# A change to a kernel

A Trainium2 kernel in raw Bass. Each change is traced through the code before it is run; then its result is given, and at the end why.

## The inputs

From the reference program:

~~~python
D_MODEL = 1024
BATCH = 1
SEQ = 256
DEPTH = 1
GRID_W = 64
CTX_LEN = 256
D_MIX = D_MODEL
D_FOURIER = D_MIX // 4
FOURIER_GROUPS = 4
D_FG = D_FOURIER // FOURIER_GROUPS
HEAD_DIM = 64
NA_HEADS = (D_MIX // 2) // HEAD_DIM
D_NA = NA_HEADS * HEAD_DIM
D_CONV = D_MIX - D_FOURIER - D_NA
CONV_WIDTH = 3
D_IN_PROJ = D_FOURIER + 3 * D_NA + 3 * D_CONV
NA_KH = 8
NA_KW = 16
NA_QB = 16
NA_KB = 32
N_GROUPS = 4
EXPERTS_PER_GROUP = 8
N_EXPERTS = N_GROUPS * EXPERTS_PER_GROUP
TOP_K = 2
D_EXPERT = 512
EPS = 1e-6
NEG_INF = -1e30
DEPTH_2 = 4
N_HEADS = D_MODEL // HEAD_DIM
SWA_KV_HEADS = max(1, N_HEADS // 8)
N_MIXERS = 3
SB_BLOCK = 128
MOBA_BLOCK = 256
MOBA_TOPK = 3
MOBA_QCHUNK = 16
SWA_WINDOW = 128
ROPE_THETA = 10000.0
D_FF = -(-8 * D_MODEL // (3 * 256)) * 256
_drawn_inputs = setup_inputs
def setup_inputs(seed=0):
    out = dict(first_inputs(seed))
    for name, value in second_inputs(seed + 1).items():
        if name != "x":
            out[name + "_2"] = value
    return out
def setup_inputs(seed=0):
    import zlib
    import numpy as np
    out = dict(_drawn_inputs(seed))
    spreads = {}
    factors = {'norm2': 2.68,
     'rpb': 8.0,
     'b_rg': 8.0,
     'b_re': 5.396,
     'norm_gain_2': 4.065,
     'moba_qk_gain_2': 8.0,
     'swa_qk_gain_2': 8.0,
     'swa_sinks_2': 200.0}
    for name, (base, spread) in spreads.items():
        noise = np.random.default_rng([zlib.crc32(name.encode()), seed]).standard_normal(out[name].shape)
        drawn = base * np.exp(spread * noise) if base else spread * noise
        out[name] = __import__('jax').numpy.asarray(drawn.astype(out[name].dtype))
    for name, factor in factors.items():
        out[name] = (out[name] * factor).astype(out[name].dtype)
    return out
~~~

## The kernel

This version passes the check below. Parts that the changes do not touch are left out, as marked.

~~~python
from contextlib import ExitStack
import numpy as np
import concourse.bass as bass
from concourse import mybir
F32 = mybir.dt.float32
F32R = mybir.dt.float32r
ALU = mybir.AluOpType
ACT = mybir.ActivationFunctionType
AX = mybir.AxisListType
P = 128
D = 1024
KT = D // P
T = 256
# ... lines 14 to 27 left out
FT = DFF // P
GU = FT // 2
MODS = 6 * KT
RING = 3
SLOT = 4096
# ... lines 33 to 57 left out
PHASES = (
    [("ada_head", N_HEAD - 1, SLOT), ("mix", 2, SLOT), ("na", 3 * NA_PAIRS, SLOT), ("out_0", 2, SLOT), ("moe", 3 * E // 2, SLOT)]
    + [ph for i in range(LAYERS) for ph in
       (*((("kv", 1, 3 * KT * P), ("qs", 2, SLOT)) if KINDS[i] == "swa" else ((f"v_{i}", 2, SLOT), (f"qk_{i}", PAIRS // 2, SLOT))),
        (f"out_{i + 1}", 2, SLOT), (f"gu_{i}", GU, SLOT), (f"down_{i}", KT, FT * P))]
)
FIRST = {}
_at = 0
for _name, _n, _ in PHASES:
    FIRST[_name] = _at
    _at += _n
def build(nc, ins, out):
    layers = range(LAYERS)
    ctx = ExitStack()
    with ctx:
        offset = {}
        def sb(name, shape):
            offset[name] = -(-nc.sbuf_base // 32) * 32
            return ctx.enter_context(nc.sbuf_tensor(name, shape, F32))
        def as_parts(name, shape):
            return nc.alloc_sbuf_tensor_at(name + "_parts", shape, F32R, offset=offset[name])
        def sem(name):
            return ctx.enter_context(nc.semaphore(name))
# ... lines 81 to 86 left out
        xsq = sb("xsq", [P, KT, T])
        xn = sb("xn", [P, KT, T])
        hT = sb("hT", [P, KT, T])
# ... lines 90 to 92 left out
        gact = [sb(f"gact{s}", [P, 2, T]) for s in range(RING)]
# ... lines 94 to 113 left out
        bank = [ctx.enter_context(nc.psum_tensor(f"bank{i}", [P, 512], F32)) for i in range(8)]
# ... lines 115 to 136 left out
        def split_views(ring, xsq, xn, hT, mixT, work, qk, qn, qr, vv):
            v = {"xsq": xsq, "hT": hT}
            v["whi"] = [(xn if f < 2 else mixT)[:, 4 * (f % 2):4 * (f % 2) + 4, :].rearrange("p a (b n) -> p (a b) n", n=P) for f in range(4)]
            v["whd"] = [b[:, 0:P * (hi - lo)] for b, lo, hi in zip(
                (flat(mixT)[:, 0:4 * T], flat(mixT)[:, 4 * T:], flat(vv), flat(work)[:, FT * T:]), parts, parts[1:])]
            v["hid_hi"] = [b[:, :].rearrange("p (t n) -> p t n", t=2) for b in (qk, qn, qr)] + [
                b[:, 2 * c:2 * c + 2, :] for b in (xn, hT) for c in range(4)]
            v["hid"] = flat(work)[:, 0:FT * T].rearrange("p (f t) -> p f t", f=FT)
            v["w_gu"] = lambda n, f: ring[n % RING][:, :].rearrange("p (k n) -> p k n", k=KT)[:, :, f * P:(f + 1) * P]
            v["w_piece"] = lambda n, f: ring[n % RING][:, f * KT * P:(f + 1) * KT * P]
            v["w_down"] = lambda n, f: ring[n % RING][:, parts[f] * P:parts[f + 1] * P]
            return v
        full = split_views(ring, xsq, xn, hT, mixT, work, qk, qn, qr, vv)
        part = split_views([as_parts(f"ring{s}", [P, SLOT]) for s in range(RING)],
# ... lines 151 to 156 stand in the diff
                    nc.alloc_sbuf_tensor_at("w_out_hi1", [P, KT, P], F32R, offset=offset["gact0"])]
        w_out_hi = [t[:, :, :] for t in w_out_hi] + part["whi"][0:2]
        piece_hi = [w_out_hi[1], w_out_hi[0], nc.alloc_sbuf_tensor_at("piece_hi2", [P, KT, P], F32R, offset=offset["qn"])[:, :, :]]
        piece_hi = [b.rearrange("p k n -> p (k n)") for b in piece_hi]
        vv_all = flat(xn).rearrange("p (t d) -> p t d", t=TT)
        htok = flat(xn).rearrange("p (t d) -> p t d", t=TT)
        pos = logit[:, :, 0:E]
        xg = flat(xsq)[:, 0:KT * PACK * CAP].rearrange("p (k n) -> p k n", k=KT)
        pick = flat(mixT)[:, 0:TT * PACK * CAP].rearrange("p (t n) -> p t n", t=TT)
        spread = flat(mixT)[:, T:2 * T].rearrange("p (t n) -> p t n", t=TT)
# ... lines 167 to 177 left out
        landed = [sem(f"landed{s}") for s in range(RING)]
        used = [sem(f"used{s}") for s in range(RING)]
        loaded, const_loaded, rest_loaded, ctx_loaded, x_loaded, bias_loaded, side_loaded, head_loaded, head_used = (
            sem(n) for n in ("loaded", "const_loaded", "rest_loaded", "ctx_loaded", "x_loaded", "bias_loaded", "side_loaded", "head_loaded", "head_used"))
        sq_added = sem("sq_added")
        ms_ready, ms_two = (sem(n) for n in ("ms_ready", "ms_two"))
        side_landed = [sem(f"side_landed{c}") for c in range(3)]
        spare_landed, spare_used, comb_made = sem("spare_landed"), sem("spare_used"), sem("comb_made")
        ada_landed = [sem(f"ada_landed{s}") for s in range(3)]
        ada_used, ada_taken, mods_taken = sem("ada_used"), sem("ada_taken"), sem("mods_taken")
        halves_landed, halves_sum = sem("halves_landed"), sem("halves_sum")
        rows_ready, ada_cols, ada_sum = sem("rows_ready"), sem("ada_cols"), sem("ada_sum")
        silu_done, mods_step, mods_ready = (sem(n) for n in ("silu_done", "mods_step", "mods_ready"))
        sq_ready, ssq_done, ln_ms, rinv_ready, xn_ready, h_ready = (
            sem(n) for n in ("sq_ready", "ssq_done", "ln_ms", "rinv_ready", "xn_ready", "h_ready"))
        y_done, x_done = sem("y_done"), sem("x_done")
        pool_made = sem("pool_made")
        mix_proj, mix_dve, dft_pe, dft_act = (sem(n) for n in ("mix_proj", "mix_dve", "dft_pe", "dft_act"))
        na = {n: sem("na_" + n) for n in (
            "qk_proj", "qk_ready", "v_ready", "scores", "s_ready", "mx", "m_ready", "e_ready", "rs", "p_ready",
            "t_done", "pt_act", "pt_dve", "o_done", "o_ready", "ada_row", "ada_done", "ada_ready")}
        sk = {n: sem("sb_" + n) for n in (
            "qk_proj", "qk_ready", "v_ready", "scores", "zm_ready", "abs", "exp", "ln", "sp_ready", "suffix",
            "w_ready", "a_ready", "o_done", "o_ready")}
        sf = {n: sem("sf_" + n) for n in (
            "qk_proj", "squared", "ssum", "ln", "rinv", "qn_ready", "rope", "rot", "qr_ready", "v_ready", "scores",
            "s_ready", "mx", "m_ready", "sink_in", "e_ready", "rs", "p_ready", "t_done", "pt_act", "pt_dve",
            "o_done", "o_ready")}
        sw = {n: sem("sw_" + n) for n in ("k_proj", "squared", "sin_ready", "k_ready")}
        route_done, route_act, route_step, hot_ready, top_ready, sel_ready, ranked, win_ready = (
            sem(n) for n in ("route_done", "route_act", "route_step", "hot_ready", "top_ready", "sel_ready", "ranked", "win_ready"))
        tok_turned, tok_act, y_sum = (sem(n) for n in ("tok_turned", "tok_act", "y_sum"))
        comb_turned, comb_ready, comb_sel, comb_bc, moe_gu, moe_silu, moe_mul, moe_hid = (
            sem(n) for n in ("comb_turned", "comb_ready", "comb_sel", "comb_bc", "moe_gu", "moe_silu", "moe_mul", "moe_hid"))
        picked, gathered, x_packed, spread_ready, spread_turned, spread_taken, e_silu, e_hidden, e_turned, e_taken, y_taken, y_spread = (
            sem(n) for n in ("picked", "gathered", "x_packed", "spread_ready", "spread_turned", "spread_taken", "e_silu", "e_hidden",
                             "e_turned", "e_taken", "y_taken", "y_spread"))
# ... lines 215 to 221 stand in the diff
            return ring[n % RING]
        def split_count(i, step, down=False):
            return (GU + KT) * i + (GU if down else 0) + step
        def wait_chunk(eng, n, r=0):
            eng.wait_ge(landed[n % RING], 16 * (n // RING + 1) + 16 * r)
        def wait_used(eng, n, r=0):
            eng.wait_ge(used[n % RING], n // RING + 1 + r)
        def steps(eng, lo, hi, body):
            rounds = (hi - lo) // RING
            if rounds >= 2:
# ... lines 232 to 240 left out
        def moe_branches(eng, expert, packed, before=None, last=None, rest=None):
# ... lines 242 to 257 left out
        def wait_expert(eng, c, h, p):
            if h:
                eng.wait_ge(ada_used, SIDE + c + 1 + 3 * p)
            else:
                wait_used(eng, FIRST["moe"] + c, p)
# ... lines 263 to 267 left out
        k_raw = gact[1][:, :, :].rearrange("p a n -> p (a n)")
        kr = gact[0]
# ... lines 270 to 274 left out
        four_heads = (qk[:, :], gact[2][:, :, :].rearrange("p a n -> p (a n)"))
# ... lines 276 to 285 left out
        def group_of(i, part):
            return (0, 0, 1, 3)[part] if i == 0 else 4 * i + part
# ... lines 288 to 321 left out
        def piece_chunk(layer, p):
            return FIRST[f"v_{layer}"] + p // 4 if p < V_PIECES else FIRST[f"qk_{layer}"] + (p - V_PIECES) // 4
# ... lines 324 to 332 left out
        def _(sp):
# ... lines 334 to 340 left out
            for name, count, width in PHASES:
                n0 = FIRST[name]
                def load(step, r):
                    if n0 + step >= RING:
                        wait_used(sp, n0 + step - RING, r)
                    sp.dma_start(slot(n0 + step)[:, 0:width], ins[name][step + RING * r]).then_inc(landed[(n0 + step) % RING], 16)
                if name == "ada_head":
                    for step in range(count):
                        load(step, 0)
                        for dst, src, landed_in in between[step]:
                            sp.dma_start(dst, src).then_inc(landed_in, 16)
# ... lines 352 to 365 left out
                if name == "mix":
                    for dst, src, landed_in in behind:
                        sp.dma_start(dst, src).then_inc(landed_in, 16)
# ... lines 369 to 372 left out
        def _(pool):
            pool.wait_ge(bias_loaded, 16)
            pool.wait_ge(rest_loaded, 16)
            for c in range(TT * NA_HEADS):
                m = nc.gpsimd.tensor_tensor(b16[:, c, :], b16[:, c, :], cst("mask_na"), ALU.add)
# ... lines 378 to 385 left out
            wait_used(pool, FIRST["out_0"] - RING)
# ... lines 387 to 409 left out
        def _(pe):
            mm = nc.tensor.matmul
            def norm(e):
                b = norm_bank(e)
                for k in range(KT):
                    pe.wait_ge(sq_ready, tiles_before(e) + k + 1)
                    m = mm(b[:, 0:T], cst("ones"), xsq[:, k, :], start=k == 0, stop=k == KT - 1)
                m.then_inc(ssq_done, 1)
            def norm_of_sums(e):
                b = norm_bank(e)
                pe.wait_ge(sq_added, (KT - 2) * (e - 4))
                mm(b[:, 0:T], cst("ones"), xsq[:, 0, :], start=True, stop=False)
                pe.wait_ge(sq_ready, tiles_before(e) + KT)
                mm(b[:, 0:T], cst("ones"), xsq[:, KT - 1, :], start=False, stop=True).then_inc(ssq_done, 1)
            def norm_twice():
                pe.wait_ge(pool_made, 2)
                for k in range(KT):
                    pe.wait_ge(sq_ready, KT * 3 + k + 1)
                    a = mm(bank[3][:, 0:T], cst("ones"), xsq[:, k, :], start=k == 0, stop=k == KT - 1)
                    b = mm(bank[2][:, 0:T], norm_sq[:, k, :], xsq[:, k, :], start=k == 0, stop=k == KT - 1)
                a.then_inc(ssq_done, 1)
                b.then_inc(ssq_done, 1)
            def project(dst, w, lo, h, ready=None):
                for k in range(KT):
                    if ready is not None:
                        pe.wait_ge(h_ready, ready + k + 1)
                    m = mm(dst, w[:, k, lo:lo + P], h[:, k, :], start=k == 0, stop=k == KT - 1)
                return m
            def rows(dst, w, lo, n, h, t0=0, t1=TT, ready=None):
                for t in range(t0, t1):
                    for k in range(KT):
                        if ready is not None and t == t0:
                            pe.wait_ge(h_ready, ready + k + 1)
                        m = mm(dst[:, t, :], h[:, k, t * P:(t + 1) * P], w[:, k, lo:lo + n], start=k == 0, stop=k == KT - 1)
                return m
            def split_product(dst, w, x, start, stop, shared=False):
# ... lines 446 to 451 stand in the diff
                g = group_of(i, 3)
                for c in range(2):
                    n = FIRST[f"out_{i + 1}"] + c
                    for f in range(4):
                        if (c, f) == (1, 0):
                            pe.wait_ge(ada_taken, g + 1)
                        pe.wait_ge(attn_lo, out_splits(i) + 4 * c + f + 1)
                        for k in range(KT):
                            if (c, f, k) == (0, 0, KT - 1):
                                if last_output:
                                    last_output()
                                pe.wait_ge(o_low, PAIRS * (i + 1))
                            m = split_product(bank[(4 + 4 * c + f) % 8][:, 0:T], (w_out_hi[f][:, k, :], part["w_gu"](n, f)[:, k, :]),
# ... lines 465 to 468 left out
            def mix_out(d, k0, k1):
                n = FIRST["out_0"] + d // 4
# ... lines 471 to 487 left out
            def four_tiles(dst, c, w):
                for k in range(4):
                    for q in range(4):
                        kk = 4 * (q // 2) + k
                        m = mm(dst[32 * q:32 * q + 32, :], c[:, kk, :], w[:, kk, q % 2 * T:(q % 2 + 1) * T], start=k == 0, stop=k == 3)
                return m
            def ada(n, dst, r=0):
                wait_chunk(pe, n, r)
                four_tiles(dst, c_wide, chunk3(n, 512)).then_inc(used[n % RING], 1)
            def ada_columns(dst, row, c):
                out4 = dst.rearrange("p (h f c) -> p f h c", h=2, f=2)
# ... lines 499 to 501 left out
            def sum_rows(m, dst):
                pe.wait_ge(ada_sum, sums_before(m) + KT)
                for q in range(4):
                    r = mm(dst[32 * q:32 * q + 32, :], cst("ones", 0, 32), ada_buffer(m)[:, q * T:(q + 1) * T], start=True, stop=True)
# ... lines 506 to 527 left out
            n = FIRST["mix"]
            wait_chunk(pe, n)
            rows(bank[0][:, :].rearrange("p (t n) -> p t n", t=TT), chunk3(n, 512), 0, T, hT, ready=0).then_inc(mix_proj, 1)
            project(bank[1][:, 0:T], chunk3(n, 512), 256, hT)
            project(bank[1][:, T:2 * T], chunk3(n, 512), 384, hT).then_inc(used[n % RING], 1)
# ... lines 533 to 537 left out
            project(bank[2][:, 0:T], chunk3(n, 512), 0, hT)
            project(bank[2][:, T:2 * T], chunk3(n, 512), 128, hT).then_inc(mix_proj, 1)
            pe.wait_ge(rinv_ready, 2)
            project(bank[3][:, 0:T], chunk3(n, 512), 256, hT)
            project(bank[3][:, T:2 * T], chunk3(n, 512), 384, hT).then_inc(used[n % RING], 1)
# ... lines 543 to 563 left out
            n0 = FIRST["na"]
            def na_pair(j, first, last):
                s = slot(n0)
                r = j
                if not last:
                    wait_chunk(pe, n0, r)
# ... lines 570 to 579 left out
                    rows(v4[:, 2:4, :], w, 2 * P, P, hcT).then_inc(used[n0 % RING], 1)
# ... lines 581 to 620 left out
            for d in range(6):
                m = mix_out(d, KT - 1, KT)
                if d % 2:
                    m.then_inc(used[FIRST["out_0"] % RING] if d == 3 else y_done, 1)
            for d in range(6, KT):
                mix_out(d, 0, KT).then_inc(used[(FIRST["out_0"] + 1) % RING] if d == 7 else y_done, 1)
# ... lines 627 to 648 left out
            n0 = FIRST["moe"]
            def expert_chunk(c, h, p):
# ... lines 651 to 653 left out
                wait_chunk(pe, n0 + c, p)
# ... lines 655 to 712 left out
            def expert(e, h, p):
                pe.wait_ge(comb_sel, e + 1)
                mm(bank[3][:, 0:T], cst("ones")[0:E, :], comb_e[:, 0:T], start=True, stop=True).then_inc(comb_bc, 1)
                w_gu = [expert_chunk(c, h, p).rearrange("p (k n) -> p k n", k=4) for c in range(2)]
# ... lines 717 to 744 left out
            def rest():
                norm_twice()
                for i in layers:
# ... lines 748 to 910 left out
                    def swa_keys():
                        n = FIRST["kv"]
                        wait_chunk(pe, n)
                        w = chunk3(n, 3 * P)
                        project(bank[0][:, 0:T], w, 0, hT, x0)
                        project(bank[0][:, T:2 * T], w, P, hT).then_inc(sw["k_proj"], 1)
                        rows(bank[1][:, 0:T].rearrange("p (t n) -> p t n", t=TT), w, 2 * P, P, hT).then_inc(used[n % RING], 1)
                        pe.wait_ge(sw["squared"], 1)
                        mm(bank[2][:, :], cst("headones"), xsq[:, 0:2, :], start=True, stop=True).then_inc(sf["ssum"], 1)
                    def swa_query(j, k0, k1):
                        n = FIRST["qs"] + j // 4
# ... lines 922 to 924 left out
                        for k in range(k0, k1):
                            m = mm(bank[j % 2][:, 0:T], w[:, k, j % 4 * P:(j % 4 + 1) * P], hT[:, k, :], start=k == 0, stop=k == KT - 1)
                        if k1 == KT:
                            m.then_inc(used[n % RING] if j % 4 == 3 else sf["qk_proj"], 1)
                    def swa_square_sum(j):
                        pe.wait_ge(sw["squared"], j + 2)
                        mm(bank[2][:, 0:T], cst("headones"), xsq[:, 0, :], start=True, stop=True).then_inc(sf["ssum"], 1)
# ... lines 932 to 991 left out
                    else:
                        moba()
                    pe.wait_ge(o_low, PAIRS * (i + 1) - 1)
                    out_proj(i, {"sb": lambda: sb_output(PAIRS - 1), "swa": lambda: swa_values(PAIRS - 1), "moba": lambda: moba_output(PAIRS - 1)}[KINDS[i]])
                    if i + 1 in layers:
                        pe.wait_ge(x_done, KT * (2 + 2 * i) + 4)
                        group_rows(group_of(i + 1, 0), "ffn", 0, 1)
                    norm_of_sums(5 + 2 * i)
                    if i + 1 in layers:
                        group_rows(group_of(i + 1, 0), "ffn", 1)
# ... lines 1002 to 1016 stand in the diff
                            pe.wait_ge(w_lo, 4 * split_count(i, 0) + f + 1)
# ... lines 1018 to 1025 stand in the diff
                    for step in range(RING):
# ... lines 1027 to 1033 stand in the diff
                    def down(step, r):
                        n = n1 + step
                        if step >= RING - 1:
                            pe.wait_ge(x_done, KT * (3 + 2 * i) + step - (RING - 1) + RING * r)
                        b = bank[5 + step % RING]
                        for f in range(4):
                            pe.wait_ge(w_lo, 4 * split_count(i, step, True) + f + 1 + 4 * RING * r)
                            for k in range(parts[f], parts[f + 1]):
                                if step == 0:
                                    pe.wait_ge(f_lo, GU * i + k // 2 + 1)
                                at = (k - parts[f]) * P
                                m = split_product(b[:, 0:T], (part["whd"][f][:, at:at + P], part["w_down"](n, f)[:, at:at + P]),
                                                  (part["hid_hi"][k // 2][:, k % 2, :], part["hid"][:, k, :]), k == 0, k == FT - 1)
                            m.then_inc(tile_done if f < 3 else used[n % RING], 1)
# ... lines 1048 to 1052 left out
        def _(act):
            A = nc.scalar.activation
# ... lines 1055 to 1058 left out
            def silu_tables():
                nc.scalar.preload_act_table(ACT.Silu)
            def norm(e, src, ready, out_t, g, shift, between=None, high=None, early=None, middle=None, mods=2):
                for k in range(KT):
# ... lines 1063 to 1066 left out
                    A(xsq[:, k, :], src[:, k, :], ACT.Square).then_inc(sq_ready, 1)
# ... lines 1068 to 1070 left out
                A(lnms, norm_bank(e)[:, 0:T], ACT.Ln, scale=1.0 / D, bias=cst("eps")).then_inc(ln_ms, 1)
                act.wait_ge(ln_ms, e + 1)
                A(rinv[:, :], lnms, ACT.Exp, scale=-0.5).then_inc(rinv_ready, 1)
                act.wait_ge(mods_ready, mods)
                for k in range(KT):
# ... lines 1076 to 1078 left out
                    if high is not None:
                        A(part["xsq"][:, k, :], xn[:, k, :], ACT.Identity, bias=shift(k)).then_inc(h_hi, 1)
                    else:
                        A(out_t[:, k, :], xn[:, k, :], ACT.Identity, scale=g(k), bias=shift(k)).then_inc(h_ready, 1)
            act.wait_ge(loaded, 16)
            A(c_wide[:, :, :].rearrange("p k (r c) -> p k r c", c=2),
              vc("c").rearrange("p (k c) -> p k c", c=2).unsqueeze(2).broadcast_to([P, KT, 16, 2]), ACT.Silu).then_inc(silu_done, 1)
            A(c2_wide[:, :, :], vc("c2").unsqueeze(2).broadcast_to([P, KT, 32]), ACT.Silu)
# ... lines 1087 to 1097 left out
            def squares(src):
                for k in range(KT):
                    A(xsq[:, k, :], src[:, k, :], ACT.Square).then_inc(sq_ready, 1)
            def inverse(e):
                act.wait_ge(ssq_done, e + 1)
                A(qn[:, T:2 * T], bank[3][:, 0:T], ACT.Ln, scale=1.0 / D, bias=cst("eps")).then_inc(ln_ms, 1)
                act.wait_ge(ln_ms, e + 1)
                A(rinv2[e], qn[:, T:2 * T], ACT.Exp, scale=-0.5).then_inc(rinv_ready, 1)
            def modulated(e, dst, g, shift):
                for k in range(KT):
                    act.wait_ge(xn_ready, KT * e + k + 1)
                    A(dst[:, k, :], xn[:, k, :], ACT.Identity, scale=g(k), bias=shift(k)).then_inc(h_ready, 1)
# ... lines 1110 to 1114 left out
            modulated(0, hT, gcol(0), scol(mod, 0))
# ... lines 1116 to 1122 left out
            copy(gact[0][:, :, :], bank[2][:, :].rearrange("p (t n) -> p t n", t=2)).then_inc(dft_act, 1)
# ... lines 1124 to 1132 left out
            def na_pair(j, first, last):
                if not first:
                    act.wait_ge(na["m_ready"], j)
                    for c in range(4):
                        m = A(prob[:, c, :], soft[:, c, :], ACT.Exp, bias=stat[:, 1, c:c + 1], accum_out=stat[:, 2, c:c + 1])
# ... lines 1138 to 1166 left out
            A(rt[:, 4, :, 0:G], rt[:, 0, :, 0:G], ACT.Exp).then_inc(route_act, 1)
            act.wait_ge(top_ready, 1)
            A(small[:, 8, :], small[:, 7, :], ACT.Exp).then_inc(route_act, 1)
            act.wait_ge(ada_used, 3)
            copy(row_out(2), four_of(group_bank("norm2", 2))).then_inc(rows_ready, 1)
            n0 = FIRST["moe"]
            def pack(p, first=False, last=False):
                for h in range(PACK):
                    e = PACK * p + h
                    wait_expert(act, 1, h, p)
                    A(ge, bank[0][:, 0:P], ACT.Silu).then_inc(e_silu, 1)
# ... lines 1178 to 1183 left out
            def expert(e, h, p):
                for f in range(FT_E):
# ... lines 1186 to 1189 left out
                    A(gact[f % 3][:, 0, :], bank[f % 3][:, 0:T], ACT.Silu).then_inc(moe_silu, 1)
# ... lines 1191 to 1202 left out
            for k in range(KT):
# ... lines 1204 to 1206 left out
                A(xsq[:, k, :], xT[:, k, :], ACT.Square).then_inc(sq_ready, 1)
            act.wait_ge(ssq_done, 5)
            A(ln_two, bank[3][:, 0:T], ACT.Ln, scale=1.0 / D, bias=cst("eps")).then_inc(ln_ms, 1)
            act.wait_ge(ln_ms, 4)
            A(ms_inv, ln_two, ACT.Exp, scale=-1.0).then_inc(ms_ready, 1)
            A(rinv[:, :], ln_two, ACT.Exp, scale=-0.5).then_inc(rinv_ready, 1)
            act.wait_ge(ms_two, 1)
            A(u_two, u_two, ACT.Ln, scale=1.0 / D, bias=cst("eps")).then_inc(ln_ms, 1)
            act.wait_ge(ln_ms, 5)
            A(r_two, u_two, ACT.Exp, scale=-0.5).then_inc(rinv_ready, 1)
            for k in range(KT):
                act.wait_ge(xn_ready, KT * 3 + k + 1)
                A(part["xsq"][:, k, :], xn[:, k, :], ACT.Identity, bias=mod[:, k:k + 1]).then_inc(h_hi, 1)
            for i in layers:
# ... lines 1221 to 1230 left out
                def cast_out(c, f):
# ... lines 1232 to 1234 left out
                    copy(w_out_hi[f], full["w_gu"](n, f)).then_inc(attn_hi, 1)
                def sb():
# ... lines 1237 to 1241 left out
                    for j in range(PAIRS + 1):
                        if j >= 1:
                            act.wait_ge(sk["zm_ready"], base + j)
                            A(lne, soft_l[:, 0:2, 0:TRI], ACT.Abs).then_inc(sk["abs"], 1)
                            act.wait_ge(sk["abs"], base + j)
                            A(lne, lne, ACT.Exp, scale=-1.0).then_inc(sk["exp"], 1)
                            act.wait_ge(sk["exp"], base + j)
                            A(lne, lne, ACT.Ln, bias=1.0).then_inc(sk["ln"], 1)
# ... lines 1250 to 1265 left out
                        if j >= 1:
                            act.wait_ge(sk["w_ready"], base + j)
                            A(probT_l[:, :, 0:TRI], prob_l[:, 2:4, 0:TRI], ACT.Exp).then_inc(sk["a_ready"], 1)
# ... lines 1269 to 1272 left out
                def moba_square(g, x):
                    wait_piece_used(act, i, V_PIECES + 4 * g + 2 * x + 1)
                    A(four_sq, bank[x][:, :], ACT.Square).then_inc(sf["squared"], 1)
                def moba_inverse(g, x):
                    act.wait_ge(sf["ssum"], 2 * g + x + 1)
                    A(four_rinv[x], bank[2][:, x * T:(x + 1) * T], ACT.Ln, scale=1.0 / HD, bias=cst("eps")).then_inc(sf["ln"], 1)
                    act.wait_ge(sf["ln"], 2 * g + x + 1)
                    A(four_rinv[x], four_rinv[x], ACT.Exp, scale=-0.5).then_inc(sf["rinv"], 1)
# ... lines 1281 to 1338 left out
                def swa_inverse(n, cols, dst_ln, dst):
                    act.wait_ge(sf["ssum"], base + n)
                    A(dst_ln, cols, ACT.Ln, scale=1.0 / HD, bias=cst("eps")).then_inc(sf["ln"], 1)
                    act.wait_ge(sf["ln"], base + n)
                    A(dst, dst_ln, ACT.Exp, scale=-0.5).then_inc(sf["rinv"], 1)
                def swa_raw(j):
                    if j % 4 == 3:
                        wait_used(act, FIRST["qs"] + j // 4)
# ... lines 1347 to 1349 left out
                    A(xsq[:, 0, :], bank[j % 2][:, 0:T], ACT.Square).then_inc(sw["squared"], 1)
                def swa_exp(j):
                    act.wait_ge(sf["m_ready"], base + j + 1)
                    for h in range(2):
                        for q, cols in enumerate((slice(0, P), slice(P, TRI))):
                            c = 2 * h + q
                            A(prob_l[:, h, cols], soft_l[:, h, cols], ACT.Exp, bias=stat[:, 1, c:c + 1], accum_out=stat[:, 2, c:c + 1])
                    act.wait_ge(sf["sink_in"], j + 1)
                    A(stat[:, 5, :], stat[:, 4, :], ACT.Exp).then_inc(sf["e_ready"], 1)
                def swa():
                    act.wait_ge(sw["k_proj"], 1)
                    copy(k_raw, bank[0][:, :])
                    A(xsq[:, 0:2, :], pair_of(bank[0]), ACT.Square).then_inc(sw["squared"], 1)
# ... lines 1363 to 1391 left out
                for f in range(4):
                    if f < 3:
                        act.wait_ge(y_done, 3 + 6 * i + f + 1)
                    else:
                        wait_used(act, FIRST[f"out_{i + 1}"])
                    cast_out(1, f)
                n0 = FIRST[f"gu_{i}"]
                n1 = FIRST[f"down_{i}"]
                def split(step, r, f, down=False):
                    n = (n1 if down else n0) + step
                    if down and step == 0 and f < 2:
                        if f == 0:
                            act.wait_ge(tile_done, 3 * split_count(i, GU))
                        else:
                            wait_used(act, n - 1)
                    elif (down or step) and f < 3:
                        act.wait_ge(tile_done, 3 * split_count(i, step - 1, down) + f + 1 + 3 * RING * r)
                    elif down or step:
                        wait_used(act, n - 1, r)
                    elif f < 2:
                        act.wait_ge(y_done, 3 + 6 * i + 3 + f + 1)
                    else:
                        wait_used(act, n0 - 1)
                    if not down and step == 1 and f < 2:
                        act.wait_ge(h_lo, split_norms(i, True) + KT)
# ... lines 1417 to 1424 stand in the diff
                        if f == 2:
                            silu(step - 1, r)
                        split(step, r, f)
                wait_chunk(act, n0)
                split(0, 0, 0)
                norm(5 + 2 * i, xT, (x_done, KT * (2 + 2 * i), 1), hT, gcol(2), scol(mod, 3 * KT), lambda: split(0, 0, 2), early=lambda: split(0, 0, 1), high=True, mods=4 + 2 * i)
                split(0, 0, 3)
                if i + 1 in layers:
                    group_out(group_of(i + 1, 0), "ffn")
                silu_tables()
                for step in range(1, RING):
                    gate_up(step, 0)
                steps(act, RING, GU, gate_up)
                def hidden(p):
                    act.wait_ge(ffn_hid, GU * i + p + 1)
                    copy(part["hid_hi"][p], hid[:, 2 * p:2 * p + 2, :]).then_inc(f_hi, 1)
                for p in range(3):
                    hidden(p)
                wait_chunk(act, n1)
                split(0, 0, 0, True)
                silu(GU - 1, 0)
                if i + 1 in layers:
                    log_exp_tables()
                for p in range(3, GU):
                    hidden(p)
                    if p == 4:
                        split(0, 0, 1, True)
                    if p == 6:
                        for f in range(2, 4):
                            split(0, 0, f, True)
                def down(step, r):
                    wait_chunk(act, n1 + step, r)
                    for f in range(4):
                        split(step, r, f, True)
# ... lines 1459 to 1464 left out
        def _(dve):
# ... lines 1466 to 1481 left out
            def split_tiles(before, shift, scaled, middle=None):
                for k in range(3):
                    scaled(k).then_inc(xn_ready, 1)
                for k in range(KT):
                    dve.wait_ge(h_hi, before + k + 1)
                    V.scalar_tensor_tensor(part["hT"][:, k, :], xn[:, k, :], mod[:, shift + k:shift + k + 1], part["xsq"][:, k, :].bitcast(F32),
                                           ALU.add, ALU.subtract).then_inc(h_lo, 1)
# ... lines 1489 to 1493 left out
            def update(c, f, n, a, g):
# ... lines 1495 to 1499 left out
                V.scalar_tensor_tensor(xT[:, d, :], bank[(4 + d) % 8][:, 0:T], mod[:, g * KT + d:g * KT + d + 1], xT[:, d, :],
                                       ALU.mult, ALU.add).then_inc(x_done, 1)
            def add_squares(e, k0, k1):
                for k in range(k0, k1):
# ... lines 1504 to 1506 left out
                    V.tensor_tensor(xsq[:, 0, :], xsq[:, 0, :], xsq[:, k, :], ALU.add).then_inc(sq_added, 1)
# ... lines 1508 to 1523 left out
            then(V.tensor_tensor(mod[:, 0:2 * KT], m2[:, :, 0], vc("b_ada", 0, 2 * KT), ALU.add), "mods")
            then(V.tensor_tensor(modc[:, :], m2[:, :, 1], vc("b_ada", 0, 2 * KT), ALU.add), "mods")
            V.scalar_tensor_tensor(gain[:, 0, :], mod[:, KT:2 * KT], 1.0, vc("norm1"), ALU.add, ALU.mult)
            V.scalar_tensor_tensor(gain[:, 1, :], modc[:, KT:2 * KT], 1.0, vc("norm1"), ALU.add, ALU.mult).then_inc(mods_ready, 1)
            normalise_in(1, ctxT)
            n = FIRST["mix"] + 1
            wait_used(dve, n)
            dve.wait_ge(dft_act, 2)
            ch, cv = gact[1], gact[2]
            then(V.tensor_tensor(ch[:, :, :], gact[0][:, :, :], bank[3][:, :].rearrange("p (t n) -> p t n", t=2), ALU.mult), "mods")
            for f in range(2):
                tap = [vc("w_conv", 3 * f + t, 1) for t in range(3)]
                then(V.tensor_scalar(cv[:, f, :], ch[:, f, :], tap[1], None, ALU.mult), "mods")
                then(V.scalar_tensor_tensor(cv[:, f, 1:T], ch[:, f, 0:T - 1], tap[0], cv[:, f, 1:T], ALU.mult, ALU.add), "mods")
# ... lines 1538 to 1542 left out
            def na_pair(j, first, last):
                if not first:
# ... lines 1545 to 1551 left out
                    V.tensor_reduce(stat[:, 0, :], soft[:, :, :], AX.X, ALU.max).then_inc(na["mx"], 1)
# ... lines 1553 to 1564 left out
                if not last:
                    wait_used(dve, FIRST["na"] + 1, j)
                    V.tensor_copy(ada_rows[:, 0, :], bank[2][:, 0:T])
                    wait_used(dve, FIRST["na"] + 2, j)
# ... lines 1569 to 1571 left out
                    wait_used(dve, FIRST["na"], j)
                    V.tensor_copy(vv[:, :, :], bank[1][:, :].rearrange("p (t n) -> p t n", t=4)).then_inc(na["v_ready"], 1)
                    dve.wait_ge(na["ada_done"], j + 1)
                    V.tensor_tensor(mod[:, bass.ds(2 * KT + 8 * j, 8)], bank[2][:, 0:8],
                                    vec[:, bass.ds(VEC["b_ada"][0] + 2 * KT + 8 * j, 8)], ALU.add).then_inc(na["ada_ready"], 1)
# ... lines 1577 to 1582 left out
            V.scalar_tensor_tensor(gain[:, 2, :], mod[:, 4 * KT:5 * KT], 1.0, vc("norm2"), ALU.add, ALU.mult).then_inc(mods_ready, 1)
            for d, (b, at) in enumerate(((0, 0), (0, T), (2, 0), (2, T), (1, 0), (1, T), (6, 0), (7, 0))):
                if d == 2 or d == 7:
                    wait_used(dve, FIRST["out_0"] + d // 4)
                elif d in (0, 4, 6):
                    dve.wait_ge(y_done, d // 2 if d else 1)
                V.scalar_tensor_tensor(xT[:, d, :], bank[b][:, at:at + T], mod[:, 2 * KT + d:2 * KT + d + 1], xT[:, d, :],
                                       ALU.mult, ALU.add).then_inc(x_done, 1)
            def take_mods(g):
# ... lines 1592 to 1594 left out
                V.tensor_tensor(mod[:, lo:lo + n], halves[:, 0, 0:n], halves[:, 1, 0:n], ALU.add).then_inc(halves_sum, 1)
                dve.wait_ge(halves_sum, g + 1)
                V.tensor_tensor(mod[:, lo:lo + n], mod[:, lo:lo + n], vc("b_ada2", MODS * i + lo, n), ALU.add).then_inc(mods_taken, 1)
                dve.wait_ge(mods_taken, g + 1)
                if g == 0 or chunks[0] % 6 == 3:
                    half = (chunks[-1] - 3) // 6 % 2
                    at = 3 * KT * half + KT
                    V.scalar_tensor_tensor(gain[:, 2 * half, :], mod[:, at:at + KT], 1.0, vc("gains2", (2 * i + half) * KT, KT),
                                           ALU.add, ALU.mult).then_inc(mods_ready, 1)
# ... lines 1604 to 1642 left out
            V.tensor_tensor(R(2), R(7), R(9), ALU.add).then_inc(sel_ready, 1)
# ... lines 1644 to 1666 left out
            V.tensor_tensor(comb[:, :, :], R(10), R(11), ALU.add).then_inc(comb_made, 1)
            dve.wait_ge(comb_made, 1)
            n0 = FIRST["moe"]
# ... lines 1670 to 1693 left out
            def expert(e, h, p):
                V.tensor_scalar(comb_e[:, :], combT[:, :], const[0:E, bass.ds(CONST["ident"][0] + e, 1)], None,
                                ALU.mult).then_inc(comb_sel, 1)
                for f in range(FT_E):
                    dve.wait_ge(moe_silu, 4 * e + f + 1)
                    V.tensor_tensor(gact[f % 3][:, 1, :], gact[f % 3][:, 0, :], bank[f % 3][:, T:2 * T], ALU.mult).then_inc(moe_mul, 1)
# ... lines 1700 to 1706 left out
                    V.tensor_tensor(hid[:, f, :], gact[f % 3][:, 1, :], bank[3][:, 0:T], ALU.mult).then_inc(moe_hid, 1)
            moe_branches(dve, expert, packed, take_comb)
            dve.wait_ge(ada_used, LATE)
            for d in range(KT):
                V.scalar_tensor_tensor(xT[:, d, :], bank[4 + d // 2][:, (d % 2) * T:(d % 2 + 1) * T],
                                       mod[:, 5 * KT + d:5 * KT + d + 1], xT[:, d, :], ALU.mult, ALU.add).then_inc(x_done, 1)
# ... lines 1713 to 1715 left out
            def low_piece(i, p):
                dve.wait_ge(attn_hi, piece_splits(i) + p + 1)
                n = piece_chunk(i, p)
                V.tensor_tensor(part["w_piece"](n, p % 4), full["w_piece"](n, p % 4), piece_hi[p % 3].bitcast(F32), ALU.subtract).then_inc(attn_lo, 1)
# ... lines 1720 to 1729 left out
            for i in layers:
# ... lines 1731 to 1738 left out
                    V.tensor_tensor(part["w_gu"](n, f), full["w_gu"](n, f), w_out_hi[f][:, :, :].bitcast(F32),
                                    ALU.subtract).then_inc(attn_lo, 1)
# ... lines 1741 to 1747 left out
                def sb():
# ... lines 1749 to 1754 left out
                    for j in range(PAIRS + 1):
                        if j >= 1:
# ... lines 1757 to 1767 left out
                            V.scalar_tensor_tensor(soft_l[:, 2:4, 0:TRI], soft_l[:, 0:2, 0:TRI], 0.0, prob_l[:, 0:2, 0:TRI],
                                                   ALU.max, ALU.add).then_inc(sk["sp_ready"], 1)
# ... lines 1770 to 1791 left out
                def moba_rope(g, x):
# ... lines 1793 to 1805 left out
                    V.tensor_tensor(four_heads[x][:, T:2 * T], four_norm[:, T:2 * T], four_sin[:, 0:T], ALU.add).then_inc(sf["qr_ready"], 1)
                def moba_maxima(j):
# ... lines 1808 to 1814 left out
                    V.tensor_reduce(stat[:, 4 * r, 1:4:2], soft_l[:, 2 * r:2 * r + 2, P:TRI], AX.X, ALU.max).then_inc(sf["mx"], 1)
# ... lines 1816 to 1873 left out
                def swa_turned(j):
# ... lines 1875 to 1878 left out
                    V.tensor_tensor(qr[:, 0:T], xn[:, 4, :], xn[:, 6, :], ALU.add).then_inc(sf["qr_ready"], 1)
                def swa_maxima(j):
                    dve.wait_ge(sf["scores"], base + j + 1)
                    for h in range(2):
                        m = V.scalar_tensor_tensor(soft_l[:, h, 0:TRI], bank[4 + h][:, 0:TRI], SCALE, cst("mask_swa"), ALU.mult, ALU.add)
                    m.then_inc(sf["s_ready"], 1)
                    dve.wait_ge(sf["s_ready"], base + j + 1)
                    V.tensor_reduce(stat[:, 6, 0:4:2], soft_l[:, 0:2, 0:P], AX.X, ALU.max)
                    V.tensor_reduce(stat[:, 6, 1:4:2], soft_l[:, 0:2, P:TRI], AX.X, ALU.max).then_inc(sf["mx"], 1)
# ... lines 1888 to 1892 left out
                def swa_scale(j):
                    dve.wait_ge(sf["e_ready"], base + j + 1)
                    V.tensor_tensor(stat[:, 7, :], stat[:, 2, :], stat[:, 5, :], ALU.add).then_inc(sf["rs"], 1)
# ... lines 1896 to 1902 left out
                def swa():
# ... lines 1904 to 1911 left out
                    wait_used(dve, FIRST["kv"])
# ... lines 1913 to 1918 left out
                    V.tensor_tensor(kr[:, :, :], xn[:, 4:6, :], xn[:, 6:8, :], ALU.add).then_inc(sw["k_ready"], 1)
# ... lines 1920 to 1949 left out
                def first_low(f):
                    dve.wait_ge(w_hi, 4 * split_count(i, 0) + f + 1)
                    n = FIRST[f"gu_{i}"]
                    V.tensor_tensor(part["w_gu"](n, f), full["w_gu"](n, f), w_out_hi[f].bitcast(F32), ALU.subtract).then_inc(w_lo, 1)
                for c in range(2):
                    for f in range(4):
                        if (c, f) == (1, 3):
                            take_mods(group_of(i, 3))
                        update(c, f, FIRST[f"out_{i + 1}"] + c, 1 + i, 2)
# ... lines 1959 to 1961 left out
                            first_low(0)
                            add_squares(5 + 2 * i, 1, 4)
                        if (c, f) == (1, 2):
                            first_low(1)
                            add_squares(5 + 2 * i, 4, KT - 1)
                def split(step, r, f, down=False):
                    dve.wait_ge(w_hi, 4 * split_count(i, step, down) + f + 1 + 4 * RING * r)
                    n = FIRST[f"down_{i}" if down else f"gu_{i}"] + step
                    if down:
                        m = V.tensor_tensor(part["w_down"](n, f), full["w_down"](n, f), part["whd"][f].bitcast(F32), ALU.subtract)
# ... lines 1972 to 1987 stand in the diff
                if i + 1 not in layers:
# ... lines 1989 to 1999 stand in the diff
                def hidden(p):
# ... lines 2001 to 2010 stand in the diff
                        split(0, 0, 1, True)
                    if p == 6:
                        for f in range(2, 4):
                            split(0, 0, f, True)
                def gated(step, r):
                    wait_used(dve, FIRST[f"down_{i}"] + step, r)
                    d = step + RING * r
                    x = xT[:, bass.ds(d, 1), :]
                    V.scalar_tensor_tensor(x, bank[5 + step % RING][:, 0:T].unsqueeze(1), mod[:, bass.ds(5 * KT + d, 1)], x,
                                           ALU.mult, ALU.add).then_inc(x_done, 1)
                def down(step, r):
                    for f in range(4):
                        if f == 2:
                            gated(step - 1, r)
                        split(step, r, f, True)
# ... lines 2026 to 2159 left out
~~~

## The check

Each version is built for the chip and then run in the instruction-level simulator with its race detector on. The run must end, and the outputs must be finite and agree with the reference within bounds. A version can fail by a data race, a semaphore race, a deadlock, NaN or inf, wrong values, a read of memory that it has not written, or a refusal by the build. The simulator fills memory that was never written with NaN and refuses most reads of bytes that still belong to an earlier tile.

## Change 1, to the kernel above

~~~diff
--- before.py
+++ after.py
@@ -151,6 +151,7 @@
                            *(as_parts(n, [P, KT, T]) for n in ("xsq", "xn", "hT", "mixT")), as_parts("work", [P, 3, 4 * 2 * T]),
                            *(as_parts(n, [P, 2 * T]) for n in ("qk", "qn", "qr")), as_parts("vv", [P, 4, P]))
         hid = full["hid"]
+        h_parts = nc.alloc_sbuf_tensor_at("h_parts", [P, 3, KT, T], F32R, offset=offset["xsq"])
         mix_hi = nc.alloc_sbuf_tensor_at("mix_hi", [P, KT, T], F32R, offset=offset["work"] + 4 * 4096)
         mix_lo = nc.alloc_sbuf_tensor_at("mix_lo", [P, KT, T], F32R, offset=offset["mixT"])
         w_out_hi = [nc.alloc_sbuf_tensor_at("w_out_hi0", [P, KT, P], F32R, offset=offset["const_sb"] + 4 * CONST["dft"][0]),
@@ -215,7 +216,7 @@
         attn_hi, attn_lo, o_low, piece_used = (sem(n) for n in ("attn_hi", "attn_lo", "o_low", "piece_used"))
         w_hi, w_lo, h_hi, h_lo, f_hi, f_lo, tile_done = (
             sem(n) for n in ("w_hi", "w_lo", "h_hi", "h_lo", "f_hi", "f_lo", "tile_done"))
-        ffn_silu, ffn_hid = sem("ffn_silu"), sem("ffn_hid")
+        ffn_silu, ffn_hid, gu_sum = sem("ffn_silu"), sem("ffn_hid"), sem("gu_sum")
         stored = sem("stored")
         block = ctx.enter_context(nc.Block())
         def slot(n):
@@ -446,6 +447,9 @@
                 for a, b in ((0, 0), (0, 1), (1, 0)):
                     m = mm(dst, w[a], x[b], start=start and (a, b) == (0, 0), stop=stop and a == 1, skip_group_check=shared)
                 return m
+            def wide_product(dst, w, k, start, stop):
+                mm(dst[:, :], w[0], h_parts[:, 0:3:2, k, :], start=start, stop=False)
+                return mm(dst[:, 0:T], w[1], h_parts[:, 0, k, :], start=False, stop=stop)
             def chunk3(n, cols):
                 return slot(n)[:, 0:KT * cols].rearrange("p (k n) -> p k n", k=KT)
             def out_proj(i, last_output=None):
@@ -1002,15 +1006,12 @@
                     n0 = FIRST[f"gu_{i}"]
                     def gate_up(step, r):
                         n = n0 + step
-                        s = step % RING
-                        if step >= RING:
-                            pe.wait_ge(ffn_hid, GU * i + step - (RING - 1) + RING * r)
                         for f in range(2 if step == 0 else 0, 4):
+                            if step > 0:
+                                pe.wait_ge(gu_sum, 4 * (GU * i + step - 1) + f + 1 + 4 * RING * r)
                             pe.wait_ge(w_lo, 4 * split_count(i, step) + f + 1 + 4 * RING * r)
                             for k in range(KT):
-                                dst = bank[2 * s + f // 2][:, f % 2 * T:(f % 2 + 1) * T]
-                                m = split_product(dst, (part["whi"][f][:, k, :], part["w_gu"](n, f)[:, k, :]), (part["xsq"][:, k, :], part["hT"][:, k, :]),
-                                                  k == 0, k == KT - 1)
+                                m = wide_product(bank[f], (part["whi"][f][:, k, :], part["w_gu"](n, f)[:, k, :]), k, k == 0, k == KT - 1)
                             m.then_inc(tile_done if f < 3 else used[n % RING], 1)
                     def first_gate_up():
                         for f in range(2):
@@ -1018,8 +1019,7 @@
                         for k in range(KT):
                             pe.wait_ge(h_lo, split_norms(i, True) + k + 1)
                             for f in range(2):
-                                m = split_product(bank[0][:, f * T:(f + 1) * T], (w_out_hi[f][:, k, :], part["w_gu"](n0, f)[:, k, :]),
-                                                  (part["xsq"][:, k, :], part["hT"][:, k, :]), (k, f) == (0, 0), k == KT - 1, True)
+                                m = wide_product(bank[f], (w_out_hi[f][:, k, :], part["w_gu"](n0, f)[:, k, :]), k, k == 0, k == KT - 1)
                                 if k == KT - 1:
                                     m.then_inc(tile_done, 1)
                     first_gate_up()
@@ -1027,7 +1027,7 @@
                         gate_up(step, 0)
                     steps(pe, RING, GU, gate_up)
                     if i + 1 in layers:
-                        pe.wait_ge(ffn_hid, GU * i + GU - 1)
+                        pe.wait_ge(gu_sum, 4 * (GU * i + GU - 1) + 1)
                         pe.wait_ge(ada_taken, group_of(i + 1, 1))
                         group_rows(group_of(i + 1, 1), "down")
                     n1 = FIRST[f"down_{i}"]
@@ -1417,8 +1417,8 @@
                     copy(w_out_hi[f] if not down and step == 0 and f < 2 else (part["whd"] if down else part["whi"])[f], (full["w_down"] if down else full["w_gu"])(n, f)).then_inc(w_hi, 1)
                 def silu(step, r):
                     s = step % RING
-                    wait_used(act, n0 + step, r)
-                    A(gact[s][:, :, :], bank[2 * s][:, :].rearrange("p (t n) -> p t n", t=2), ACT.Silu).then_inc(ffn_silu, 1)
+                    act.wait_ge(gu_sum, 4 * (GU * i + step) + 2 + 4 * RING * r)
+                    A(gact[s][:, :, :], gact[s][:, :, :], ACT.Silu).then_inc(ffn_silu, 1)
                 def gate_up(step, r):
                     wait_chunk(act, n0 + step, r)
                     for f in range(4):
@@ -1972,16 +1972,22 @@
                     else:
                         m = V.tensor_tensor(part["w_gu"](n, f), full["w_gu"](n, f), part["whi"][f].bitcast(F32), ALU.subtract)
                     m.then_inc(w_lo, 1)
-                def product(step, r):
-                    s = step % RING
-                    dve.wait_ge(ffn_silu, GU * i + step + 1 + RING * r)
-                    V.tensor_tensor(hid[:, bass.ds(2 * step + 2 * RING * r, 2), :], gact[s][:, :, :],
-                                    bank[2 * s + 1][:, :].rearrange("p (t n) -> p t n", t=2), ALU.mult).then_inc(ffn_hid, 1)
-                def gate_up(step, r):
+                def gather_halves(step, f):
+                    if f < 3:
+                        dve.wait_ge(tile_done, 3 * split_count(i, step) + (2 if step == 0 and f == 0 else f + 1))
+                    else:
+                        wait_used(dve, FIRST[f"gu_{i}"] + step)
+                    V.tensor_reduce(gact[step % RING][:, f, :] if f < 2 else hid[:, 2 * step + f - 2, :],
+                                    bank[f][:, :].rearrange("p (n t) -> p t n", n=2), AX.X, ALU.add).then_inc(gu_sum, 1)
+                def product(step):
+                    dve.wait_ge(ffn_silu, GU * i + step + 1)
+                    two = hid[:, 2 * step:2 * step + 2, :]
+                    V.tensor_tensor(two, gact[step % RING][:, :, :], two, ALU.mult).then_inc(ffn_hid, 1)
+                def gate_up(step):
                     for f in range(4):
-                        if f == 2:
-                            product(step - 1, r)
-                        split(step, r, f)
+                        gather_halves(step - 1, f)
+                        split(step, 0, f)
+                    product(step - 1)
                 if i + 1 in layers:
                     split(0, 0, 2)
                 normalise_split(5 + 2 * i, split_norms(i, True), 2, 3 * KT)
@@ -1989,11 +1995,11 @@
                     split(0, 0, 2)
                 split(0, 0, 3)
                 for step in range(1, RING):
-                    gate_up(step, 0)
+                    gate_up(step)
                     if step == 2 and i + 1 in layers:
                         take_mods(group_of(i + 1, 0))
                 for step in range(RING, GU):
-                    gate_up(step, 0)
+                    gate_up(step)
                     if i + 1 in layers and step < RING + 6:
                         half = (step - RING) % 2
                         sum_chunk(12 * (i + 1) + 3 + (step - RING) // 2, 4 * half, 4 * half + 4)
@@ -2001,10 +2007,12 @@
                     dve.wait_ge(f_hi, GU * i + p + 1)
                     two = slice(2 * p, 2 * p + 2)
                     V.tensor_tensor(part["hid"][:, two, :], hid[:, two, :], part["hid_hi"][p].bitcast(F32), ALU.subtract).then_inc(f_lo, 1)
-                for p in range(3):
-                    hidden(p)
+                for f in range(3):
+                    gather_halves(GU - 1, f)
+                    hidden(f)
+                gather_halves(GU - 1, 3)
                 split(0, 0, 0, True)
-                product(GU - 1, 0)
+                product(GU - 1)
                 for p in range(3, GU):
                     hidden(p)
                     if p == 4:
~~~

### Trace

1. Hunks in order.
 - `h_parts`, an F32R alias [P,3,KT,T] placed at the offset of `xsq`.
 - New semaphore `gu_sum`.
 - `wide_product`: two matmuls per k, one over 512 columns and one over 256.
 - PE `gate_up`: tile f now uses `bank[f]`; the `ffn_hid` wait gives way to a `gu_sum` wait.
 - `first_gate_up`: banks 0 and 1 in place of two halves of bank 0.
 - PE wait before `group_rows(..., "down")`: `ffn_hid` becomes `gu_sum`.
 - ACT `silu`: in place on `gact[s]`, waiting on `gu_sum`.
 - DVE: `gather_halves` writes `gact` or `hid`; `product` works in place on `hid`; `gate_up` is reordered.
 - DVE loops lose their r argument.
 - DVE tail: gathers of step 10 are interleaved with `hidden(f)`, followed by `product(GU - 1)`.

2. Constants. D_FF = 11*256 = 2816, so FT = 22 and GU = 11. Steps 0 to 10 run per layer. RING = 3.

3. Does `h_parts` name the right bytes? `xsq`, `xn` and `hT` are allocated in consecutive lines, each 8*256*4 = 8192 bytes per partition, a multiple of 32. Hence index 0 is `xsq` and index 2 is `hT`. `0:3:2` picks high and low parts. ACT writes the high part through `part["xsq"]` and DVE the low one through `part["hT"]`, both F32R. `h_lo` is raised after the DVE op that itself waited on `h_hi`, so PE's `h_lo` wait covers both. Closed.

4. Is the arithmetic the old three products? For each k, columns 0:256 receive whi*xhi, then wlo*xhi; columns 256:512 receive whi*xlo. Output is 512 fp32, exactly one 2 KiB bank, which the Trainium skill's PSUM page allows. Start is set only on the k = 0 wide matmul, which clears and covers the whole bank, and the later narrow matmul adds. Stop is set only on the narrow one; the PSUM page says `last_mm` has no observable effect. Summing t = 0 and t = 256 with the `(n t) -> p t n` view along X gives the three terms. Values agree. How the group check views columns 256:512 is not printed.

5. Can PE overwrite a bank before it is gathered? At step 1, f = 0 the wait is 4*(11i+0)+1, the first gather of step 0. At step 4 in the loop (step 4, r = 0): 4*(11i+3)+f+1. At r = 1, 12 is added, three steps of four. At step 10, 4*(11i+9)+f+1. Each gather raises the count once, 44 per layer. The counts match.

6. Does the gather see a complete bank? Step 0, f = 0 waits `3 * split_count(i, 0) + 2`; f = 1 waits the same +2; f = 2 waits +3; f = 3 waits on `used`. At k = 7 the first loop raises `tile_done` for f = 0 and then f = 1, so both are done. Middle step 5: +3*5+f+1. This matches three `tile_done` increments per step, whether gate or down.

7. Do banks 1 to 3 start free? `update` reads `bank[(4 + d) % 8]`, banks 0 to 3 for d = 4..7. `h_lo` comes from DVE after those updates in queue order, and the normalisation consumes all of x. Closed for those readers. The banks of `group_rows` are in left-out lines, so the wait `4 * (GU * i + GU - 1) + 1` before "down" proves only bank 0 free, and neither that bank nor the "ffn" one is printed.

8. Is there a cycle? Take step 1. DVE gathers (0,0), splits f = 0, gathers (0,1), splits f = 1. ACT copies f = 0 and 1 after `tile_done`, then `silu(0)` waits `gu_sum` 4*11i+2, already reached, then copies f = 2. DVE then gathers (0,2) and splits f = 2, and so on to f = 3. PE tile f of step 1 needs only gather f and split f. No cycle. At the tail, DVE's `hidden(0..2)` needs `f_hi` from ACT's `hidden(0..2)`, which needs `ffn_hid` 1 to 3, raised long before, and ACT's `silu(10)` needs gathers (10,0) and (10,1), which precede. That also ends.

9. Is `gact[s]` safe? Gathers f = 0 and 1 write it, ACT waits for both, runs Silu in place and raises `ffn_silu`; the product waits for that. Reuse three steps later follows that product on the same queue, and the gather there waits for a PE tile that had itself waited for a gather behind that product. Closed.

10. Who orders the bytes of `hid` read by `product`? The writers are DVE gathers f = 2 and f = 3:
 `hid[:, 2 * step + f - 2, :]`.
 The reader is DVE too:
 `dve.wait_ge(ffn_silu, GU * i + step + 1)` then `V.tensor_tensor(two, gact[...], two, ALU.mult)`.
 The only wait is on `ffn_silu`. ACT raised it after `gu_sum` reached 4*(11i+step)+2, which proves gathers 0 and 1 only. For step 0 the product needs counts 3 and 4, while the wait proves 2.

11. Does another wait in between supply them? After gather (0,2) the DVE queue runs split(1,2), gather (0,3), split(1,3), product(0). Split(1,2) waits `w_hi`; ACT's copy there waits `tile_done` from PE. Gather (0,3) waits `used` of chunk 0, raised by PE's step 0. Split(1,3) waits the `w_hi` of an ACT copy that waits that same `used`. PE's step 1 does wait for `gu_sum` 3 and 4, but DVE waits on none of step 1's results before product(0). Neither hid row is covered.

12. Does the engine's queue order suffice? The Trainium skill's VectorE page says that the drain does not make a same-engine read-after-write safe and that a semaphore is needed; it also measured that one intervening DVE op removes the stale read on silicon. Here one split separates gather 3 from product. That makes stale silicon values unlikely, yet no semaphore orders the two accesses. The printed kernel waits on its own DVE increments for such dependencies: `halves_sum`, `mods_taken`, and `s_ready` in `swa_maxima`. The old `product` read only ACT's `gact` and PE's bank, so this dependency is new.

13. Middle and last trips. Step 5 repeats it with rows 10 and 11: four gathers, wait proving two. At the tail, gather (10,3) is followed by split(0,0,0,True), whose `w_hi` comes from ACT waiting on PE counts; product(10) again proves only two gathers. The pattern is the same on every step, and every layer reaches it.

14. Weighing. Values, counts, bank reuse and progress hold on the printed lines. The left-out group banks are a possible extra conflict. The first certain defect is at product(0): `hid` rows 0 and 1 are read and rewritten with no wait for gathers 2 and 3. A race detector that asks for a semaphore between DVE instructions should report it; one that accepts queue order would let it pass. The forecast is a data race.

Verdict before the run: it fails with a data race (chance of passing: 30 in 100).

### Result

The version read memory that it had not written, or went out of bounds.

~~~text
RuntimeError: Attempt to read data for sbuf tensor h_parts_61 (id: 57) accessed memory that's potentially conflicting with
  - xsq_parts_52 (line 78, 
~~~

## Trying a fix

The message names a read through `h_parts_61` of bytes belonging to `xsq_parts_52`; the rest is cut. Right addresses do not suffice: the simulator refuses most reads of bytes that belong to another tensor. ACT writes the high part through `part["xsq"]`, DVE the low part through `part["hT"]`, then the change's `wide_product` reads both through `h_parts`. Step 3 closed this on offsets and waits alone. Writers and readers need one tensor. Rebinding both `part` entries to rows 0 and 2 of `h_parts` covers every user of that table and keeps the wide matmul. The weight and `hid` views need no such cure. Separately, step 10's defect lies behind this failure: `product` reads `hid` rows with gathers 2 and 3 unawaited. It needs `gu_sum` at four counts per step.

~~~diff
--- before.py
+++ after.py
@@ -153,4 +153,5 @@
         hid = full["hid"]
         h_parts = nc.alloc_sbuf_tensor_at("h_parts", [P, 3, KT, T], F32R, offset=offset["xsq"])
+        part["xsq"], part["hT"] = h_parts[:, 0, :, :], h_parts[:, 2, :, :]
         mix_hi = nc.alloc_sbuf_tensor_at("mix_hi", [P, KT, T], F32R, offset=offset["work"] + 4 * 4096)
         mix_lo = nc.alloc_sbuf_tensor_at("mix_lo", [P, KT, T], F32R, offset=offset["mixT"])
@@ -1982,4 +1983,5 @@
                 def product(step):
                     dve.wait_ge(ffn_silu, GU * i + step + 1)
+                    dve.wait_ge(gu_sum, 4 * (GU * i + step + 1))
                     two = hid[:, 2 * step:2 * step + 2, :]
                     V.tensor_tensor(two, gact[step % RING][:, :, :], two, ALU.mult).then_inc(ffn_hid, 1)
~~~

Both halves are now written and read through `h_parts`, and `product` waits for all four gathers, which precede it in DVE's queue, so no cycle arises. No space is added. Row 1 still belongs to `xn`; a check over the whole span of `0:3:2` would object, though strided `w_gu` reads already pass beside rewritten columns. Left-out users of `part` and the group check's view of the unstopped columns 256:512 remain risks. Passing is somewhat likelier than not. Chance of passing: 62 in 100.

The patched version passed the check.

The run confirms that the two hunks together pass in the simulator; neither was tested alone, and no chip run was made. The first cures the refusal with addresses and order unchanged, so that hunk changes only what the checker sees; the second closes a real gap in the wait. The first hunk does not cover "every user of that table", only the users of its two entries: `part["hid_hi"][7:11]` still lies over row 2 under the name of `hT`'s own parts tensor, and is both written and read under it. The wide matmul stays, and only `product` waits for more. "Row 1 still belongs to `xn`" holds only at step 0: from step 1 `whi[0]` and `whi[1]` lie there as F32R parts. Left-out users of `part` were a stated guess.

## Why change 1 failed

The rule that decides the case comes from the check's wording: most reads of bytes that still belong to an earlier tile are refused. Before the change PE read `part["xsq"]` and `part["hT"]`, the very tensors that ACT and DVE write, so each reader shared its writer's tensor.

On a chip both names are the same addresses, and `pe.wait_ge(h_lo, ...)` follows the writes through `h_hi`, so the bytes would be right; for this fault only the checker objects. Not run on a chip.

The wait in `product` is a separate matter. Before the change that line read only `gact` and a PSUM bank, so it read nothing that its own engine had written. No run shows what the checker says without the wait.

The trace in hindsight. Step 3 went wrong. It asked "Does `h_parts` name the right bytes?", found that the addresses and the wait agree, and closed. A search for any write to `h_parts`, set beside the stated rule of the check, would have shown the refusal: the printed lines have none, and both writers are printed.

Steps 10 to 12 named a missing wait between the gathers and `product`. The gap is real in the code, since the wait on `ffn_silu` proves two gathers of four, and the patched version closes it. Step 14 was wrong to call it the first certain defect, since the read through `h_parts` in `first_gate_up` comes before any gather.

To carry over. When a change adds a second tensor name over bytes already in use, find who writes under that very name before its first read; matching addresses and a correct semaphore wait do not satisfy a checker that tracks which tensor owns the bytes.
